# A change to a kernel

A Trainium2 kernel in Tile. Each change is traced through the code before it is run; then its result is given, and at the end why.

## The inputs

From the reference program:

~~~python
D_MODEL = 1024
BATCH = 1
SEQ = 1024
DEPTH = 2
GRID_W = 64
ROPE_THETA = 10000.0
Q_BLOCK = 128
EPS = 1e-6
GQA_HEADS = 8
GQA_KV_HEADS = 2
GQA_GROUP = GQA_HEADS // GQA_KV_HEADS
GQA_HEAD_DIM = D_MODEL // 16
GQA_Q_W = GQA_HEADS * GQA_HEAD_DIM
GQA_KV_W = GQA_KV_HEADS * GQA_HEAD_DIM
MLA_HEADS = 8
MLA_NOPE_DIM = D_MODEL // 16
MLA_ROPE_DIM = D_MODEL // 32
MLA_V_DIM = D_MODEL // 16
MLA_QK_DIM = MLA_NOPE_DIM + MLA_ROPE_DIM
MLA_Q_RANK = (3 * D_MODEL) // 8
MLA_KV_RANK = D_MODEL // 4
MLA_OUT_W = MLA_HEADS * MLA_V_DIM
D_FF = 4 * D_MODEL
SPLIT_SIZES = (GQA_Q_W, GQA_KV_W, GQA_KV_W, MLA_Q_RANK, MLA_KV_RANK, MLA_ROPE_DIM, 2 * D_MODEL)
IN_W = sum(SPLIT_SIZES)
SPLIT_POINTS = [int(v) for v in np.cumsum(SPLIT_SIZES)[:-1]]
kernel_name = "hybrid_gqa_mla_sandwich_encoder"
_drawn_inputs = setup_inputs
def setup_inputs(seed: int = 0) -> dict:
    key = jax.random.key(seed)
    ks = jax.random.split(key, 20)
    f32 = jnp.float32
    def w(k, fan_in, fan_out):
        return jax.random.normal(k, (DEPTH, fan_in, fan_out), f32) * fan_in ** -0.5
    def gain(k, n):
        return 1.0 + 0.05 * jax.random.normal(k, (DEPTH, n), f32)
    return {
        "x": jax.random.normal(ks[0], (BATCH, SEQ, D_MODEL), f32),
        "w_in": w(ks[1], D_MODEL, IN_W),
        "b_gate": 0.1 * jax.random.normal(ks[2], (DEPTH, 2 * D_MODEL), f32),
        "q_norm_g": gain(ks[3], GQA_HEAD_DIM),
        "k_norm_g": gain(ks[4], GQA_HEAD_DIM),
        "q_a_norm_g": gain(ks[5], MLA_Q_RANK),
        "kv_a_norm_g": gain(ks[6], MLA_KV_RANK),
        "w_q_up": w(ks[7], MLA_Q_RANK, MLA_HEADS * MLA_QK_DIM),
        "w_kv_up": w(ks[8], MLA_KV_RANK, MLA_HEADS * (MLA_NOPE_DIM + MLA_V_DIM)),
        "w_branch_a": w(ks[9], GQA_Q_W, D_MODEL),
        "w_branch_b": w(ks[10], MLA_OUT_W, D_MODEL),
        "w_o": w(ks[11], D_MODEL, D_MODEL),
        "w_ffn_up": w(ks[12], D_MODEL, D_FF),
        "w_ffn_down": w(ks[13], D_FF, D_MODEL),
        "pre_mix_g": gain(ks[14], D_MODEL),
        "post_mix_g": gain(ks[15], D_MODEL),
        "pre_ffn_g": gain(ks[16], D_MODEL),
        "post_ffn_g": gain(ks[17], D_MODEL),
    }
def setup_inputs(seed=0):
    import zlib
    import numpy as np
    out = dict(_drawn_inputs(seed))
    spreads = {}
    factors = {'k_norm_g': 2.802, 'q_a_norm_g': 4.168}
    for name, (base, spread) in spreads.items():
        noise = np.random.default_rng([zlib.crc32(name.encode()), seed]).standard_normal(out[name].shape)
        drawn = base * np.exp(spread * noise) if base else spread * noise
        out[name] = __import__('jax').numpy.asarray(drawn.astype(out[name].dtype))
    for name, factor in factors.items():
        out[name] = (out[name] * factor).astype(out[name].dtype)
    return out
~~~

## The kernel

This version passes the check below. Parts that the changes do not touch are left out, as marked.

~~~python
import math
from contextlib import ExitStack
import concourse.bass as bass
import concourse.tile as tile
from concourse import mybir
from concourse.masks import make_identity
from concourse._compat import with_exitstack
F16 = mybir.dt.float16
F32 = mybir.dt.float32
I32 = mybir.dt.int32
AF = mybir.ActivationFunctionType
ALU = mybir.AluOpType
AX = mybir.AxisListType
PSUM = bass.MemoryType.PSUM
DRAM = bass.MemoryType.DRAM
EPS = 1e-6
# ... lines 17 to 19 left out
NM = 30
NPT = 6
NP = 4
NST = 2
NW = 4
# ... lines 25 to 34 left out
):
    nc = tc.nc
    V, S, G, TE, SY = nc.vector, nc.scalar, nc.gpsimd, nc.tensor, nc.sync
    depth = w_in.shape[0]
    D = 1024
    sb = ctx.enter_context(tc.tile_pool(name="sb", bufs=1))
    ps = ctx.enter_context(tc.tile_pool(name="ps", bufs=1, space=PSUM))
    dr = ctx.enter_context(tc.tile_pool(name="dr", bufs=1, space=DRAM))
    cnt = [0]
    def nm(s):
        cnt[0] += 1
        return f"{s}_{cnt[0]}"
    def mt(shape, dt=F16):
        return sb.tile(shape, dt, tag="m", name=nm("m"), bufs=NM)
    def ptt(shape, dt=F16):
        return sb.tile(shape, dt, tag="pt", name=nm("pt"), bufs=NPT)
    def wt(shape, dt=F16):
        return sb.tile(shape, dt, tag="w", name=nm("w"), bufs=NW)
    def wk(shape=(128, 1024), dt=F32):
        return sb.tile(list(shape), dt, tag="p", name=nm("p"), bufs=NP)
    def gt(shape, dt=F32):
# ... lines 56 to 76 stand in the diff
    V.memset(ones, 1.0)
    cosb = sb.tile([128, 8, 32], F32, tag="cosb", name="cosb")
    sinb = sb.tile([128, 8, 32], F32, tag="sinb", name="sinb")
    SY.dma_start(out=cosb, in_=cos_b.rearrange("(b p) d -> p b d", p=128))
    SY.dma_start(out=sinb, in_=sin_b.rearrange("(b p) d -> p b d", p=128))
    def ts(o, i, s1, op0, s2=None, op1=None, e=V):
        if op1 is None:
            e.tensor_scalar(out=o, in0=i, scalar1=s1, scalar2=None, op0=op0)
        else:
            e.tensor_scalar(out=o, in0=i, scalar1=s1, scalar2=s2, op0=op0, op1=op1)
    def tt(o, a, b, op, e=V):
        e.tensor_tensor(out=o, in0=a, in1=b, op=op)
    def mul(o, a, b, e=V):
        tt(o, a, b, ALU.mult, e)
    def sub(o, a, b, e=V):
        tt(o, a, b, ALU.subtract, e)
    def add(o, a, b, e=V):
        tt(o, a, b, ALU.add, e)
    def stt(o, a, s, b, op0, op1):
        V.scalar_tensor_tensor(out=o, in0=a, scalar=s, in1=b, op0=op0, op1=op1)
    def act(o, i, f=AF.Copy, **k):
        S.activation(o, i, f, **k)
    def pow2(b2, n, s, inv):
        t = sm(n, I32)
        ts(t, b2.bitcast(I32), 24, ALU.logical_shift_right)
        if s is not None:
            ts(s.bitcast(I32), t, -8388608.0, ALU.mult, 204.0 * 8388608.0, ALU.add)
        if inv is not None:
            ts(inv.bitcast(I32), t, 8388608.0, ALU.mult, 50.0 * 8388608.0, ALU.add)
    def rsqrt(v, n, scale=None):
# ... lines 107 to 123 left out
        if n == 1:
            ts(p, p, h, ALU.mult, 1.875, ALU.add)
        else:
            mul(p, p, h)
            ts(p, p, 1.875, ALU.add)
        if scale is None:
            mul(y2, y1, p)
        else:
            stt(y2, p, scale, y1, ALU.mult, ALU.mult)
# ... lines 133 to 161 stand in the diff
        res = []
        for _ in wprep_steps(blocks, alloc, res):
            pass
        return res
    def load_gain(gd, n, alloc=mt):
        g = alloc([128, n], F32)
        SY.dma_start(out=g, in_=gd.unsqueeze(0).broadcast_to([128, n]))
        return g
    def gain_b2(g, n, k):
        m, b = sm(), lay(1)
        V.tensor_reduce(out=m, in_=g, axis=AX.X, op=ALU.max, apply_absolute_value=True)
        mul(b, m, m)
        ts(b, b, float(k), ALU.mult)
        return b
    def transposes(src, n, w=128):
        tp = psB()
        for i in range(n):
            TE.transpose(tp[:w, i, :], src[:, i * w : (i + 1) * w], ident)
        return tp
    def utiles():
        return {(kh, th, hl): mt([128, 4, 512]) for th in range(2) for kh in range(2) for hl in range(2)}
    def rstd(srcs, k):
        n = len(srcs)
        ss, v = sm(n), sm(n)
# ... lines 186 to 189 left out
    def prenorm(tb0, xts, uns, g, su, U):
# ... lines 191 to 193 left out
        for i in range(n):
# ... lines 195 to 198 left out
            for kh in range(2):
                tp = transposes(un[:, kh * 512 : (kh + 1) * 512], 4)
# ... lines 201 to 203 left out
    def postnorm(tb0, srcs, g, xsrc, xdst, e):
# ... lines 205 to 210 left out
        for i, t in enumerate(srcs):
            stt(t, t, r[:, i : i + 1], g, ALU.mult, ALU.mult)
            add(t, t, xts[i], e)
            SY.dma_start(out=xdst[(tb0 + i) * 128 : (tb0 + i + 1) * 128, :], in_=t)
        return xts
    def kview(w, k0, nk, c0, n):
        return w[k0 * 128 : (k0 + nk) * 128, c0 : c0 + n].rearrange("(k p) n -> p k n", p=128)
    def mm3(o, lh, ll, rh, rl, first, last):
        TE.matmul(o, lh, rh, start=first, stop=False)
        TE.matmul(o, lh, rl, start=False, stop=False)
        TE.matmul(o, ll, rh, start=False, stop=last)
    x1 = [dr.tile([1024, D], F32, tag=f"x1{i}", name=f"x1{i}") for i in range(depth)]
# ... lines 223 to 229 stand in the diff
        SY.dma_start(out=g2[:, 0, :], in_=q_norm_g[l].unsqueeze(0).broadcast_to([128, 64]))
        SY.dma_start(out=g2[:, 1, :], in_=k_norm_g[l].unsqueeze(0).broadcast_to([128, 64]))
        cs = mt([128, 2, 8, 64], F32)
# ... lines 233 to 243 stand in the diff
            s_ = cs[:, 1].rearrange("p b (a h d) -> p b a h d", a=2, h=2)
            gg = g2[:, i, :].rearrange("p (a h d) -> p a h d", a=2, h=2)
# ... lines 246 to 382 stand in the diff
        TE.transpose(pd[:, :16], bg, ident[:16, :16])
        nbg = sb.tile([128, 16], F32, tag="nbg", name=nm("nbg"), bufs=1)
        V.tensor_copy(out=nbg, in_=pd[:, :16])
        gate_pos = [0]
        gate_live = {}
        NGM = 32 * 24
        def gate_matmuls(n):
            for _ in range(n):
                g, i = divmod(gate_pos[0], 24)
                nb, n2, th = g // 4, g // 2 % 2, g % 2
                wh, wl = wg[nb][0][0], wg[nb][1][0]
# ... lines 394 to 398 left out
                gate_pos[0] += 1
        gate_scale = {}
        def gate_out(g):
            nb, n, th = g // 4, g // 2, g % 2
            if nb not in gate_scale:
                gate_scale[nb] = lay(1)
                mul(gate_scale[nb], wg[nb][2], su_inv)
            e = gt([128, 512])
            act(e, gate_live.pop(g), AF.Identity, scale=gate_scale[nb], bias=nbg[:, n : n + 1])
# ... lines 408 to 414 stand in the diff
                for n in range(2):
                    oo = o[:, n * 512 : (n + 1) * 512]
# ... lines 417 to 422 stand in the diff
                q0 = (qb % 4) * 128
                qh_, ql_ = (QK[qb // 4, hl][:, i, q0 : q0 + 128] for hl in range(2))
                for n in range(2):
                    mm3(o[:, n * 512 : (n + 1) * 512], qh_, ql_, QK[n, 0][:, 2 + i, :], QK[n, 1][:, 2 + i, :], True, True)
            return f
        mla, wcache, prep = {}, {}, {}
        def mla_weights():
            w = []
            yield from wprep_steps([kview(w_kv_up[l], 0, 2, 0, 1024)], wt, w)
            (kvh,), (kvl,), kvinv, f2kv = w
            b2, b3 = sm(), sm()
            mul(b2, f2kv, b2ck)
            tt(b3, b2, b2kr, ALU.max)
# ... lines 436 to 446 stand in the diff
            (h,), (lo,), inv, f2 = w
            b2, s, iq, cq = sm(), lay(1), lay(1), lay(1)
# ... lines 449 to 463 stand in the diff
            qc, th, c0 = (pr % 2) * 192, tb // 4, (tb % 4) * 128
            pd = psD()
            for k in range(3):
                mm3(pd[:, :192], CQ[th, 0][:, k, c0 : c0 + 128], CQ[th, 1][:, k, c0 : c0 + 128],
                    wqh[:, k, qc : qc + 192], wql[:, k, qc : qc + 192], k == 0, k == 2)
            for k in range(2):
                mm3(pd[:, 192:448], CK[0][:, k, tb * 128 : (tb + 1) * 128], CK[1][:, k, tb * 128 : (tb + 1) * 128],
# ... lines 471 to 478 stand in the diff
            qk = w2[:, :384].rearrange("p (i d) -> p i d", d=96)
            act(qk[:, 0:2, :], pd[:, :192].rearrange("p (i d) -> p i d", d=96), AF.Copy, scale=cq)
            kv = pd[:, 192:448].rearrange("p (i d) -> p i d", d=128)
            act(qk[:, 2:4, 0:64], kv[:, :, 0:64], AF.Copy, scale=csk)
            vh = VB[:, 0, tb, :].rearrange("p (i d) -> p i d", d=64)
            act(vh, kv[:, :, 64:128], AF.Copy, scale=csv)
            stt(VB[:, 1, tb, :].rearrange("p (i d) -> p i d", d=64), kv[:, :, 64:128], csv, vh,
                ALU.mult, ALU.subtract)
            for i in range(2):
                ts(qk[:, 2 + i, 64:96], kro[:, tb, :], sk, ALU.mult, 1.0, ALU.mult, G)
            tmp = w2[:, 384:448].rearrange("p (i d) -> p i d", d=32)
            rope_b(qk[:, 0:2, 64:96], qk[:, 0:2, 64:96], tmp, tb, 2, G)
            prep[pr, tb] = qk
        def prep_trans(pr, tb):
            qk = prep.pop((pr, tb))
            QK = mla[pr][0]
            th, c0 = tb // 4, (tb % 4) * 128
            tp = psB()
            for i in range(4):
                TE.transpose(tp[:96, i, :], qk[:, i, :], ident)
            o = QK[th, 0][:, :, c0 : c0 + 128]
            act(o, tp[:96])
            sub(QK[th, 1][:, :, c0 : c0 + 128], tp[:96], o)
        YA = [[mt([128, 2, 1024]) for hl in range(2)] for i in range(2)]
        YB = []
        NU = 128
# ... lines 505 to 511 stand in the diff
            units.append(unit(u))
            pa = psA()
            units[u][0](pa)
            live[u] = pa
        def bias(u):
            nb = sm()
            V.tensor_scalar(out=gt([128, 1024], F16), in0=live[u], scalar1=units[u][1][:, 1:2], scalar2=None,
                            op0=ALU.mult, op1=ALU.min, accum_out=nb)
            live[u] = (live[u], nb)
        def expo(u):
            pa, nb = live[u]
# ... lines 523 to 531 left out
        def trans(u):
            P = live.pop(u)
            g, i, j = u // 4, units[u][7], units[u][8]
            if j == 0:
                PTs[g, i] = [ptt([128, 8, 256]) for hl in range(2)]
            ph, pl = PTs[g, i]
            tps = [transposes(P[:, hf * 512 : (hf + 1) * 512], 4) for hf in range(2)]
            for hf in range(2):
                act(ph[:, hf * 4 : hf * 4 + 4, j * 128 : (j + 1) * 128], tps[hf], AF.Copy, scale=PSC)
            def low():
                for hf in range(2):
                    stt(pl[:, hf * 4 : hf * 4 + 4, j * 128 : (j + 1) * 128], tps[hf], PSC,
                        ph[:, hf * 4 : hf * 4 + 4, j * 128 : (j + 1) * 128], ALU.mult, ALU.subtract)
            return low
        def av_part(g, part, pc):
            for c in range(part * 4, part * 4 + 4):
                for v, p in ((0, 0), (0, 1), (1, 0)):
                    for i in range(2):
                        VT, vc = units[g * 4 + 2 * i][2:4]
                        TE.matmul(pc[64 * i : 64 * i + 64, :256], VT[:, v, c, vc : vc + 64], PTs[g, i][p][:, c, :],
                                  start=(c == 0 and v == 0 and p == 0), stop=(c == 7 and v == 1))
            if part == 1:
                pend.append((g, pc))
        def av_out(g, pc):
            Y, pr, q2 = units[g * 4][4:7]
            o = Y[pr // 2][0][:, pr % 2, q2 * 256 : (q2 + 1) * 256]
# ... lines 558 to 601 stand in the diff
                    av_part(*av.pop(0))
# ... lines 603 to 621 stand in the diff
        sn = sinb[:, tb, :].rearrange("p (a e d) -> p a e d", a=2, e=2)
        for a in range(2):
            for e in range(2):
                mul(tr[:, :, a, e, :], rr[:, :, a, 1 - e, :],
                    sn[:, a, e, :].unsqueeze(1).to_broadcast([128, nh, 8]), e_)
        mul(o, r, cosb[:, tb, :].unsqueeze(1).to_broadcast([128, nh, 32]), e_)
        add(o, o, tmp, e_)
# ... lines 629 to 639 stand in the diff
        for _ in wo_weights(l, 1, wo[1]):
            pass
        ws = []
        for (h, lo, inv, _), iv in zip(mw[0], (ivA, ivB)):
            c = lay(1)
            mul(c, inv, iv)
            ws.append((h, lo, c))
        res = []
        for th in range(2):
            mf = [mt([128, 2, 512], F32) for _ in range(4)]
            ms = sm(8)
            for n in range(8):
# ... lines 652 to 655 left out
                pa = psA()
                for i, Y in ((0, YA), (1, YB)):
                    wh, wl, c = ws[i]
# ... lines 659 to 684 left out
        for tb in range(8):
# ... lines 686 to 705 left out
    def ffn(l, U, su_inv, wup0, wnext, tail):
        NCH = 8
        acc = [None] * 8
        st = {}
        wup, wdn = {0: wup0, 1: [up_weights(l, 1, b, wt) for b in range(2)]}, {}
        wdn[0] = down_weights(l, 0)
        def up(ch):
# ... lines 713 to 741 left out
            HT = [[mt([128, 2, 1024]) for hl in range(2)] for i in range(2)]
# ... lines 743 to 747 left out
        def down(ch):
# ... lines 749 to 754 left out
            for tb in range(8):
                pa = psA()
                for k in range(4):
                    hh, hl = (HT[k // 2][e][:, k % 2, tb * 128 : (tb + 1) * 128] for e in range(2))
# ... lines 759 to 772 left out
        for ch in range(1, NCH):
            up(ch)
            down(ch - 1)
        down(NCH - 1)
    def gain_scale(gd):
        g = load_gain(gd, D)
        b2 = gain_b2(g, D, D)
        s, inv = lay(1), lay(1)
        pow2(b2, 1, s, inv)
# ... lines 782 to 803 stand in the diff
        Uf = utiles()
        wup0 = [up_weights(l, 0, b, mt) for b in range(2)]
        out_proj(l, res, wo, gm, xcur, gp, sf, Uf)
        last = l == depth - 1
        nxt = {}
# ... lines 809 to 815 stand in the diff
            uns = postnorm(tb, a, hold["gpost"], x1[l], x2[l], G if tb < 6 else V)
            if not last:
                prenorm(tb, a, uns, hold["gain"][0], hold["gain"][2], nxt)
        ffn(l, Uf, sf_inv, wup0, ffn_next, tail)
        if not last:
            U, w1 = nxt, hold["w1"]
            _, b2u, su, su_inv = hold["gain"]
        xcur = x2[l]
_INS = ['x', 'w_in', 'b_gate', 'q_norm_g', 'k_norm_g', 'q_a_norm_g', 'kv_a_norm_g',
        'w_q_up', 'w_kv_up', 'w_branch_a', 'w_branch_b', 'w_o', 'w_ffn_up', 'w_ffn_down',
        'pre_mix_g', 'post_mix_g', 'pre_ffn_g', 'post_ffn_g']
def _rope_tables(seq, rot, grid_w=64, theta=10000.0):
# ... lines 828 to 832 left out
    inv = np.float32(theta) ** (-np.arange(0, half, 2, dtype=np.float32) / np.float32(half))
# ... lines 834 to 838 left out
def kernel(**inputs):
# ... lines 840 to 846 left out
    def put(name, a):
        arrays[f"in_{name}_dram"] = a
        args.append(nc.dram_tensor(f"in_{name}_dram", a.shape, _mybir.dt.from_np(a.dtype), kind="ExternalInput").ap())
# ... lines 850 to 852 left out
    cb, sb_ = _rope_tables(1024, 32)
# ... lines 854 to 860 left out
~~~

## The check

Each version is built for the chip and then run in the instruction-level simulator with its race detector on. The run must end, and the outputs must be finite and agree with the reference within bounds. A version can fail by a data race, a semaphore race, a deadlock, NaN or inf, wrong values, a read of memory that it has not written, or a refusal by the build. The simulator fills memory that was never written with NaN and refuses most reads of bytes that still belong to an earlier tile. Tile gives a tile its slot at its first write; tiles of one tag take their slots in the order in which the code first writes them, while other ready work may be reordered; a deadlock over slots is found when the kernel is built.

## Change 1, to the kernel above

~~~diff
--- before.py
+++ after.py
@@ -56,21 +56,20 @@
         return sb.tile(shape, dt, tag="g", name=nm("g"), bufs=NG)
     def sm(n=1, dt=F32):
         if n <= 4:
-            return sb.tile([128, 4], dt, tag="sm", name=nm("sm"), bufs=40)[:, :n]
-        return sb.tile([128, 16], dt, tag="sm16", name=nm("sm16"), bufs=8)[:, :n]
+            return sb.tile([128, 4], dt, tag="sm", name=nm("sm"), bufs=28)[:, :n]
+        return sb.tile([128, 16], dt, tag="sm16", name=nm("sm16"), bufs=7)[:, :n]
     def sc(n=1):
         assert n <= 4
-        return sb.tile([128, 4], F32, tag="sc", name=nm("sc"), bufs=16)[:, :n]
+        return sb.tile([128, 4], F32, tag="sc", name=nm("sc"), bufs=8)[:, :n]
     def lay(n):
-        return sb.tile([128, 4], F32, tag="lay", name=nm("lay"), bufs=48)[:, :n]
+        return sb.tile([128, 4], F32, tag="lay", name=nm("lay"), bufs=32)[:, :n]
     def psA(cols=1024):
         return ps.tile([128, 1024], F32, tag="A", name=nm("A"), bufs=2)[:, :cols]
     def psB():
-        return ps.tile([128, 4, 128], F32, tag="B", name=nm("B"), bufs=2)
+        return ps.tile([128, 4, 128], F32, tag="B", name=nm("B"), bufs=4)
     def psC():
-        return ps.tile([128, 512], F32, tag="C", name=nm("C"), bufs=1)
-    def psD():
-        return ps.tile([128, 512], F32, tag="D", name=nm("D"), bufs=1)
+        return psB().rearrange("p a b -> p (a b)")
+    psD = psC
     ident = sb.tile([128, 128], F32, tag="ident", name="ident")
     make_identity(nc, ident)
     ones = sb.tile([128, 128], F32, tag="ones", name="ones")
@@ -133,29 +132,45 @@
         return y2
     def bcast(ap, n):
         return ap.to_broadcast([128, n])
-    def wprep_steps(blocks, alloc, res):
+    def wprep_steps(blocks, alloc, res, cut=1):
         nb = len(blocks)
-        fs = lay(nb)
-        sts, hs, ls = [], [], []
-        for i, b in enumerate(blocks):
+        hs, ls, parts = [], [], []
+        def flat(t):
+            return t.rearrange("p k n -> p (k n)")
+        fs = sm(nb * cut)
+        sts = []
+        for b in blocks:
             _, nk, n = b.shape
-            st = sb.tile([128, 2048], F32, tag="st", name=nm("st"), bufs=NST)
-            st = st[:, : nk * n].rearrange("p (k n) -> p k n", n=n)
-            SY.dma_start(out=st, in_=b)
+            sts.append(sb.tile([128, 2048], F32, tag="st", name=nm("st"), bufs=NST)[:, : nk * n])
+            SY.dma_start(out=sts[-1].rearrange("p (k n) -> p k n", n=n), in_=b)
+        yield 1
+        for b, st in zip(blocks, sts):
+            _, nk, n = b.shape
             h, lo = alloc([128, nk, n]), alloc([128, nk, n])
-            act(h, st, AF.Square, accum_out=fs[:, i : i + 1])
-            sts.append(st), hs.append(h), ls.append(lo)
-            yield 1
+            hs.append(h), ls.append(lo)
+            m = nk * n // cut
+            for j in range(cut):
+                p = slice(j * m, j * m + m)
+                i = len(parts)
+                parts.append((st[:, p], flat(h)[:, p], flat(lo)[:, p]))
+                act(parts[i][1], parts[i][0], AF.Square, accum_out=fs[:, i : i + 1])
+                yield 1
+        f1 = fs
+        if nb * cut > 1:
+            f1 = sm()
+            V.tensor_reduce(out=f1, in_=fs, axis=AX.X, op=ALU.add)
         pd = psB()[:, 0, :]
-        for i in range(nb):
-            TE.matmul(pd[:, 0:1], ones, fs[:, i : i + 1], start=(i == 0), stop=(i == nb - 1))
+        TE.matmul(pd[:, 0:1], ones, f1, start=True, stop=True)
         f2, s, inv = lay(1), lay(1), lay(1)
         V.tensor_copy(out=f2, in_=pd[:, 0:1])
         pow2(f2, 1, s, inv)
         res += [hs, ls, inv, f2]
         yield 1
-        for st, h, lo in zip(sts, hs, ls):
-            act(h, st, AF.Copy, scale=s)
+        for st, h, lo in parts:
+            if cut > 1:
+                ts(h, st, s, ALU.mult, 1.0, ALU.mult, G)
+            else:
+                act(h, st, AF.Copy, scale=s)
             stt(lo, st, s, h, ALU.mult, ALU.subtract)
             yield 1
     def wprep(blocks, alloc):
@@ -223,7 +238,8 @@
     x2 = [dr.tile([1024, D], F32, tag=f"x2{i}", name=f"x2{i}") for i in range(depth - 1)] + [out]
     gates_d = [dr.tile([16, 128, 1024], F32, tag=f"gd{i}", name=f"gd{i}") for i in range(depth)]
     def mix_weights(l):
-        return [wprep([kview(w_in[l], 0, 8, cb * 256, 256)], wt) for cb in range(2)]
+        w = [[], []]
+        return w, [wprep_steps([kview(w_in[l], 0, 8, c, 256)], wt, r) for c, r in zip((512, 0), w)]
     def mixer(l, U, su_inv, b2u, w1, wnext):
         wi = w_in[l]
         g2 = mt([128, 2, 64], F32)
@@ -233,11 +249,11 @@
         SY.dma_start(out=cs[:, 0], in_=cos_a.rearrange("(b p) d -> p b d", p=128))
         SY.dma_start(out=cs[:, 1], in_=sin_a.rearrange("(b p) d -> p b d", p=128))
         tabs = []
-        sqk, iqk = lay(2), lay(2)
+        sk, iqk = lay(1), lay(1)
+        b2gq, b2gk = (gain_b2(g2[:, i, :], 64, k) for i, k in enumerate((1, 64)))
+        pow2(b2gk, 1, sk, iqk)
+        ts(g2[:, 1, :], g2[:, 1, :], sk, ALU.mult)
         for i in range(2):
-            b2 = gain_b2(g2[:, i, :], 64, 64)
-            pow2(b2, 1, sqk[:, i : i + 1], iqk[:, i : i + 1])
-            ts(g2[:, i, :], g2[:, i, :], sqk[:, i : i + 1], ALU.mult)
             tb_ = mt([128, 2, 8, 64], F32)
             mul(tb_[:, 0], cs[:, 0], g2[:, i, :].unsqueeze(1).to_broadcast([128, 8, 64]))
             o = tb_[:, 1].rearrange("p b (a h d) -> p b a h d", a=2, h=2)
@@ -246,137 +262,169 @@
             for h in range(2):
                 mul(o[:, :, :, h, :], s_[:, :, :, h, :], gg[:, :, 1 - h, :].unsqueeze(1).to_broadcast([128, 8, 2, 16]))
             tabs.append(tb_)
-        kapA = lay(2)
-        mul(kapA[:, 0:1], iqk[:, 0:1], iqk[:, 1:2])
-        ts(kapA[:, 1:2], kapA[:, 0:1], -0.125, ALU.mult)
-        ts(kapA[:, 0:1], kapA[:, 0:1], 0.125, ALU.mult)
-        Q = {}
-        KHH = KLL = VA = None
+        U0 = [[U[k // 4, th, 0] for k in range(8)] for th in range(2)]
+        U1 = [[U[k // 4, th, 1] for k in range(8)] for th in range(2)]
+        def proj(pa, tb, wh, wl):
+            th, c0 = tb // 4, (tb % 4) * 128
+            for k in range(8):
+                mm3(pa, U0[th][k][:, k % 4, c0 : c0 + 128], U1[th][k][:, k % 4, c0 : c0 + 128],
+                    wh(k), wl(k), k == 0, k == 7)
+        def rope_a(z, b_, tab, tbs, nh):
+            q6 = z.rearrange("p t (h a e d) -> p t h a e d", h=nh, a=2, e=2)
+            b6 = b_.rearrange("p t (h a e d) -> p t h a e d", h=nh, a=2, e=2)
+            n = tbs.stop - tbs.start
+            sn = tab[:, 1, tbs, :].rearrange("p t (a e d) -> p t a e d", a=2, e=2)
+            for a in range(2):
+                for e in range(2):
+                    mul(b6[:, :, :, a, e, :], q6[:, :, :, a, 1 - e, :],
+                        sn[:, :, a, e, :].unsqueeze(2).to_broadcast([128, n, nh, 16]), G)
+            q4 = z.rearrange("p t (h d) -> p t h d", d=64)
+            mul(q4, q4, tab[:, 0, tbs, :].unsqueeze(2).to_broadcast([128, n, nh, 64]))
+        def twice(z, b_, nh):
+            qd = gt([128, nh, 2, 64])
+            z, b_ = (t.rearrange("p (h d) -> p h d", d=64) for t in (z, b_))
+            add(qd[:, :, 0, :], z, b_)
+            add(qd[:, :, 1, :], z, b_, G)
+            return qd.rearrange("p h e d -> p (h e d)")
+        (wkvh,), (wkvl,), winv, f2 = w1[0]
+        wq, wkv = [], []
+        steps_q = wprep_steps([kview(wi, 4 * i, 4, 768, 384) for i in range(2)], ptt, wq)
+        steps_kv = wprep_steps([kview(wi, 4 * i, 4, 1152, 288) for i in range(2)], mt, wkv)
+        KHH, KLL = mt([128, 2, 1024]), mt([128, 2, 1024])
+        VA = mt([128, 2, 8, 128])
         ivA = lay(1)
-        wg = []
-        for cb in range(3):
-            (wh,), (wl,), winv, f2 = w1[cb]
-            if cb == 1:
-                wq = wprep([kview(wi, 4 * i, 4, 768, 384) for i in range(2)], ptt)
-            elif cb == 2:
-                wkv = wprep([kview(wi, 4 * i, 4, 1152, 288) for i in range(2)], mt)
-            c = sc()
-            mul(c, winv, su_inv)
-            nh = 4 if cb < 2 else 2
-            n = nh * 64
-            tab = tabs[0] if cb < 2 else tabs[1]
-            if cb < 2:
-                for th in range(2):
-                    Q[cb, th] = mt([128, 4, 512])
-            else:
-                KHH, KLL = mt([128, 2, 1024]), mt([128, 2, 1024])
-                VA = mt([128, 2, 8, 128])
-                b2, sv, cv = sm(), sc(), sc()
-                mul(b2, f2, b2u)
-                pow2(b2, 1, sv, ivA)
-                mul(cv, c, sv)
-            for th in range(2):
-                z, b_ = wk([128, 4, n]), wk([128, 4, n])
-                for t in range(4):
-                    tb, c0 = th * 4 + t, t * 128
-                    pa = psA(256)
-                    for k in range(8):
-                        mm3(pa, U[k // 4, th, 0][:, k % 4, c0 : c0 + 128], U[k // 4, th, 1][:, k % 4, c0 : c0 + 128],
-                            wh[:, k, :], wl[:, k, :], k == 0, k == 7)
-                    act(z[:, t, :], pa[:, :n], AF.Copy, scale=c)
-                    if cb == 2:
-                        act(VA[:, 0, tb, :], pa[:, 128:256], AF.Copy, scale=cv)
-                        stt(VA[:, 1, tb, :], pa[:, 128:256], cv, VA[:, 0, tb, :], ALU.mult, ALU.subtract)
-                hh = 4 * nh
-                act(b_, z, AF.Square)
-                ss, v = sm(hh), sm(hh)
-                V.tensor_reduce(out=ss, in_=b_.rearrange("p t (h d) -> p (t h) d", d=64), axis=AX.X, op=ALU.add)
-                ts(v, ss, 1.0 / 64, ALU.mult, EPS, ALU.add)
-                r = rsqrt(v, hh)
-                q3 = z.rearrange("p t (h d) -> p (t h) d", d=64)
-                mul(q3, q3, r.unsqueeze(2).to_broadcast([128, hh, 64]))
-                q6 = z.rearrange("p t (h a e d) -> p t h a e d", h=nh, a=2, e=2)
-                b6 = b_.rearrange("p t (h a e d) -> p t h a e d", h=nh, a=2, e=2)
-                sn = tab[:, 1, th * 4 : th * 4 + 4, :].rearrange("p t (a e d) -> p t a e d", a=2, e=2)
-                for a in range(2):
-                    for e in range(2):
-                        mul(b6[:, :, :, a, e, :], q6[:, :, :, a, 1 - e, :],
-                            sn[:, :, a, e, :].unsqueeze(2).to_broadcast([128, 4, nh, 16]))
-                q4 = z.rearrange("p t (h d) -> p t h d", d=64)
-                b4 = b_.rearrange("p t (h d) -> p t h d", d=64)
-                mul(q4, q4, tab[:, 0, th * 4 : th * 4 + 4, :].unsqueeze(2).to_broadcast([128, 4, nh, 64]))
-                for t in range(4):
-                    tb, c0 = th * 4 + t, t * 128
-                    qd = gt([128, nh, 2, 64])
-                    add(qd[:, :, 0, :], q4[:, t], b4[:, t])
-                    add(qd[:, :, 1, :], q4[:, t], b4[:, t], G)
-                    tp = transposes(qd.rearrange("p h e d -> p (h e d)"), nh)
-                    if cb < 2:
-                        o = Q[cb, th][:, :, c0 : c0 + 128]
-                        act(o, tp)
-                        sub(o[64:128], tp[64:128], o[64:128])
-                    else:
-                        o = KHH[:, :, tb * 128 : (tb + 1) * 128]
-                        act(o, tp[:, :2, :])
-                        sub(KLL[:, :, tb * 128 : (tb + 1) * 128], tp[:, :2, :], o)
-            if cb == 0:
-                w1.append(wprep([kview(wi, 0, 8, 512, 256)], wt))
-            else:
-                wg.append(wprep([kview(wi, 0, 8, 1440 + (cb - 1) * 256, 256)], wt))
+        c, b2, sv, cv = sc(), sm(), sc(), sc()
+        mul(c, winv, su_inv)
+        mul(b2, f2, b2u)
+        pow2(b2, 1, sv, ivA)
+        mul(cv, c, sv)
+        for th in range(2):
+            z, b_ = wk([128, 4, 128]), wk([128, 4, 128])
+            for t in range(4):
+                tb = th * 4 + t
+                pa = psA(256)
+                proj(pa, tb, lambda k: wkvh[:, k, :], lambda k: wkvl[:, k, :])
+                act(z[:, t, :], pa[:, :128], AF.Copy, scale=c)
+                act(VA[:, 0, tb, :], pa[:, 128:256], AF.Copy, scale=cv)
+                stt(VA[:, 1, tb, :], pa[:, 128:256], cv, VA[:, 0, tb, :], ALU.mult, ALU.subtract)
+            for _ in (steps_q, steps_kv)[th]:
+                pass
+            act(b_, z, AF.Square)
+            ss, v = sm(8), sm(8)
+            V.tensor_reduce(out=ss, in_=b_.rearrange("p t (h d) -> p (t h) d", d=64), axis=AX.X, op=ALU.add)
+            ts(v, ss, 1.0 / 64, ALU.mult, EPS, ALU.add)
+            r = rsqrt(v, 8)
+            q3 = z.rearrange("p t (h d) -> p (t h) d", d=64)
+            mul(q3, q3, r.unsqueeze(2).to_broadcast([128, 8, 64]))
+            rope_a(z, b_, tabs[1], slice(th * 4, th * 4 + 4), 2)
+            for t in range(4):
+                tb = th * 4 + t
+                tp = transposes(twice(z[:, t], b_[:, t], 2), 2)
+                o = KHH[:, :, tb * 128 : (tb + 1) * 128]
+                act(o, tp[:, :2, :])
+                sub(KLL[:, :, tb * 128 : (tb + 1) * 128], tp[:, :2, :], o)
         gqk = mt([128, 640], F32)
         SY.dma_start(out=gqk[:, :384], in_=q_a_norm_g[l].unsqueeze(0).broadcast_to([128, 384]))
         SY.dma_start(out=gqk[:, 384:], in_=kv_a_norm_g[l].unsqueeze(0).broadcast_to([128, 256]))
         b2cq, b2ck = gain_b2(gqk[:, :384], 384, 384), gain_b2(gqk[:, 384:], 256, 256)
-        scq, icq, sck, ick = lay(1), lay(1), lay(1), lay(1)
-        pow2(b2cq, 1, scq, icq)
-        pow2(b2ck, 1, sck, ick)
-        qh, ql, qinv, _ = wq
+        qh, ql, qinv, f2q = wq
         kh_, kl_, kinv, f2kr = wkv
-        b2kr = lay(1)
+        b2kr, icq, ick = lay(1), lay(1), lay(1)
+        c2, cs2, b2, s = sc(2), sc(2), sm(2), sm(2)
         mul(b2kr, f2kr, b2u)
-        c2, cs2 = sc(2), sc(2)
-        mul(c2[:, 0:1], qinv, su_inv)
-        mul(c2[:, 1:2], kinv, su_inv)
-        mul(cs2[:, 0:1], c2[:, 0:1], scq)
-        mul(cs2[:, 1:2], c2[:, 1:2], sck)
+        for i, (g_, f2, inv, ic, k) in enumerate(((b2cq, f2q, qinv, icq, 384), (b2ck, f2kr, kinv, ick, 256))):
+            mul(b2[:, i : i + 1], f2, b2u)
+            mul(b2[:, i : i + 1], b2[:, i : i + 1], g_)
+            ts(b2[:, i : i + 1], b2[:, i : i + 1], 1.0 / k, ALU.mult)
+            pow2(b2[:, i : i + 1], 1, s[:, i : i + 1], ic)
+            mul(c2[:, i : i + 1], inv, su_inv)
+        mul(cs2, c2, s)
         CQ = {(th, hl): mt([128, 3, 512]) for th in range(2) for hl in range(2)}
         CK = [mt([128, 2, 1024]) for hl in range(2)]
         kro = sb.tile([128, 8, 32], F32, tag="kro", name=nm("kro"))
-        for th in range(2):
-            cns = []
-            ss, v = sm(8), sm(8)
-            for t in range(4):
-                tb, c0 = th * 4 + t, t * 128
-                pa = psA()
-                for k in range(8):
-                    uh = U[k // 4, th, 0][:, k % 4, c0 : c0 + 128]
-                    ul = U[k // 4, th, 1][:, k % 4, c0 : c0 + 128]
-                    mm3(pa[:, :384], uh, ul, qh[k // 4][:, k % 4, :], ql[k // 4][:, k % 4, :], k == 0, k == 7)
-                    mm3(pa[:, 512:800], uh, ul, kh_[k // 4][:, k % 4, :], kl_[k // 4][:, k % 4, :], k == 0, k == 7)
-                cn = wk()
-                cns.append(cn)
-                act(cn[:, 704:960], pa[:, 512:768], AF.Square, scale=c2[:, 1:2], accum_out=ss[:, 4 + t : 5 + t])
-                act(cn[:, :384], pa[:, :384], AF.Square, scale=c2[:, 0:1], accum_out=ss[:, t : t + 1])
-                ts(cn[:, :384], pa[:, :384], cs2[:, 0:1], ALU.mult)
-                act(cn[:, 384:640], pa[:, 512:768], AF.Copy, scale=cs2[:, 1:2])
-                act(cn[:, 640:672], pa[:, 768:800], AF.Copy, scale=c2[:, 1:2])
-                rope_b(kro[:, tb, :].unsqueeze(1), cn[:, 640:672].unsqueeze(1), cn[:, 672:704].unsqueeze(1), tb, 1, G)
-            ts(v[:, 0:4], ss[:, 0:4], 1.0 / 384, ALU.mult, EPS, ALU.add)
-            ts(v[:, 4:8], ss[:, 4:8], 1.0 / 256, ALU.mult, EPS, ALU.add)
-            r = rsqrt(v, 8)
-            for t in range(4):
-                tb, c0 = th * 4 + t, t * 128
-                cn = cns[t]
-                stt(cn[:, :384], cn[:, :384], r[:, t : t + 1], gqk[:, :384], ALU.mult, ALU.mult)
-                stt(cn[:, 384:640], cn[:, 384:640], r[:, 4 + t : 5 + t], gqk[:, 384:], ALU.mult, ALU.mult)
-                tp = transposes(cn[:, :384], 3)
-                o = CQ[th, 0][:, :, c0 : c0 + 128]
-                act(o, tp[:, :3, :])
-                sub(CQ[th, 1][:, :, c0 : c0 + 128], tp[:, :3, :], o)
-                tp = transposes(cn[:, 384:640], 2)
-                o = CK[0][:, :, tb * 128 : (tb + 1) * 128]
-                act(o, tp[:, :2, :])
-                sub(CK[1][:, :, tb * 128 : (tb + 1) * 128], tp[:, :2, :], o)
+        ssc = sm(16)
+        for tb in range(8):
+            th, c0 = tb // 4, (tb % 4) * 128
+            pa = psA()
+            proj(pa[:, :384], tb, lambda k: qh[k // 4][:, k % 4, :], lambda k: ql[k // 4][:, k % 4, :])
+            proj(pa[:, 512:800], tb, lambda k: kh_[k // 4][:, k % 4, :], lambda k: kl_[k // 4][:, k % 4, :])
+            cn = wk()
+            stt(cn[:, :384], pa[:, :384], cs2[:, 0:1], gqk[:, :384], ALU.mult, ALU.mult)
+            stt(cn[:, 384:640], pa[:, 512:768], cs2[:, 1:2], gqk[:, 384:], ALU.mult, ALU.mult)
+            act(cn[:, 640:672], pa[:, 768:800], AF.Copy, scale=c2[:, 1:2])
+            sq = gt([128, 1024], F16)
+            act(sq[:, :384], pa[:, :384], AF.Square, scale=c2[:, 0:1], accum_out=ssc[:, tb : tb + 1])
+            act(sq[:, 384:640], pa[:, 512:768], AF.Square, scale=c2[:, 1:2], accum_out=ssc[:, 8 + tb : 9 + tb])
+            rope_b(kro[:, tb, :].unsqueeze(1), cn[:, 640:672].unsqueeze(1), cn[:, 672:704].unsqueeze(1), tb, 1, G)
+            for o0, n, dst in ((0, 3, [CQ[th, hl][:, :, c0 : c0 + 128] for hl in range(2)]),
+                               (384, 2, [CK[hl][:, :, tb * 128 : (tb + 1) * 128] for hl in range(2)])):
+                tp = transposes(cn[:, o0 : o0 + n * 128], n)
+                act(dst[0], tp[:, :n, :])
+                sub(dst[1], tp[:, :n, :], dst[0])
+        vc = sm(16)
+        ts(vc[:, :8], ssc[:, :8], 1.0 / 384, ALU.mult, EPS, ALU.add)
+        ts(vc[:, 8:], ssc[:, 8:], 1.0 / 256, ALU.mult, EPS, ALU.add)
+        rc = sb.tile([128, 16], F32, tag="rc", name=nm("rc"))
+        rsc = sb.tile([128, 4, 8], F32, tag="rsc", name=nm("rsc"))
+        V.tensor_copy(out=rc, in_=rsqrt(vc, 16))
+        Q, wg, q_live, q_c, q_ss = {}, [], {}, {}, {}
+        kq = sb.tile([128, 2, 2, 16, 2], F32, tag="kq", name=nm("kq"))
+        def q_mm(cb, tb):
+            (wh,), (wl,), inv, f2 = w1[1 + cb]
+            if tb == 0:
+                Q[cb, 0], Q[cb, 1] = mt([128, 4, 512]), mt([128, 4, 512])
+                b2, s, iq = sm(), sm(), lay(1)
+                mul(b2, f2, b2u)
+                mul(b2, b2, b2gq)
+                pow2(b2, 1, s, iq)
+                c, cz, kp = lay(1), lay(1), lay(1)
+                mul(c, inv, su_inv)
+                mul(cz, c, s)
+                mul(kp, iq, iqk)
+                ts(kp, kp, 0.125, ALU.mult)
+                q_c[cb] = c, cz, kp
+            pa = psB().rearrange("p a b -> p (a b)")[:, :256]
+            proj(pa, tb, lambda k: wh[:, k, :], lambda k: wl[:, k, :])
+            q_live[cb, tb] = pa
+        def q_evac(cb, tb):
+            pa = q_live[cb, tb]
+            c, cz, _ = q_c[cb]
+            if tb % 4 == 0:
+                q_ss[cb, tb // 4] = sm(16)
+            zz = gt([128, 2, 1, 256])
+            z, b_ = zz[:, 0], zz[:, 1]
+            act(b_[:, 0, :], pa, AF.Square, scale=c)
+            act(z[:, 0, :], pa, AF.Copy, scale=cz)
+            V.tensor_reduce(out=q_ss[cb, tb // 4][:, (tb % 4) * 4 : (tb % 4) * 4 + 4],
+                            in_=b_[:, 0, :].rearrange("p (h d) -> p h d", d=64), axis=AX.X, op=ALU.add)
+            rope_a(z, b_, tabs[0], slice(tb, tb + 1), 4)
+            q_live[cb, tb] = twice(z[:, 0], b_[:, 0], 4)
+        def q_trans(cb, tb):
+            c0 = (tb % 4) * 128
+            tp = transposes(q_live.pop((cb, tb)), 4)
+            o = Q[cb, tb // 4][:, :, c0 : c0 + 128]
+            act(o, tp)
+            sub(o[64:128], tp[64:128], o[64:128])
+        def q_kappa(cb, th):
+            v = sm(16)
+            ts(v, q_ss.pop((cb, th)), 1.0 / 64, ALU.mult, EPS, ALU.add)
+            r = rsqrt(v, 16)
+            ts(kq[:, cb, th, :, 0], r, q_c[cb][2], ALU.mult)
+            ts(kq[:, cb, th, :, 1], kq[:, cb, th, :, 0], -1.0, ALU.mult)
+        def in_weights(c, res):
+            return wprep_steps([kview(wi, 0, 8, c, 256)], wt, res)
+        for tb in range(8):
+            q_mm(0, tb)
+            q_evac(0, tb)
+            q_trans(0, tb)
+            if tb % 4 == 3:
+                q_kappa(0, tb // 4)
+        w1.append([])
+        for _ in in_weights(256, w1[2]):
+            pass
+        wg.append([])
+        for _ in in_weights(1440, wg[0]):
+            pass
         bg = gt([16, 128])
         SY.dma_start(out=bg, in_=b_gate[l].rearrange("(n p) -> n p", p=128))
         pd = psD()
@@ -408,7 +456,7 @@
             SY.dma_start(out=gates_d[l][n, :, th * 512 : (th + 1) * 512], in_=e)
         def gate_weights(nb):
             wg.append([])
-            yield from wprep_steps([kview(wi, 0, 8, 1440 + nb * 256, 256)], wt, wg[nb])
+            yield from in_weights(1440 + nb * 256, wg[nb])
         def qkA(h, qb):
             def f(o):
                 st = Q[h // 4, qb // 4][:, h % 4, (qb % 4) * 128 : (qb % 4 + 1) * 128]
@@ -417,6 +465,8 @@
                     TE.matmul(oo, st, KHH[:, h // 4, n * 512 : (n + 1) * 512], start=True, stop=False)
                     TE.matmul(oo, st, KLL[:, h // 4, n * 512 : (n + 1) * 512], start=False, stop=True)
             return f
+        def kapA(h, qb):
+            return kq[:, h // 4, qb // 4, (qb % 4) * 4 + h % 4, :]
         def qkB(pr, i, qb):
             def f(o):
                 QK = mla[pr][0]
@@ -436,11 +486,11 @@
             sk, ik, sv, iv = lay(1), lay(1), lay(1), lay(1)
             pow2(b3, 1, sk, ik)
             pow2(b2, 1, sv, iv)
-            ckv, csk, csv = lay(1), lay(1), lay(1)
+            ckv = lay(1)
             mul(ckv, kvinv, ick)
-            mul(csk, ckv, sk)
-            mul(csv, ckv, sv)
-            wcache["kv"] = (kvh, kvl, sk, ik, csk, csv, iv)
+            for i, s in ((2, sk), (3, sv)):
+                ts(rsc[:, i, :], rc[:, 8:], ckv, ALU.mult, s, ALU.mult)
+            wcache["kv"] = (kvh, kvl, sk, ik, iv)
         def mla_qweights(i):
             w = []
             yield from wprep_steps([kview(w_q_up[l], 0, 3, i * 384, 384)], wt, w)
@@ -449,15 +499,15 @@
             mul(b2, f2, b2cq)
             pow2(b2, 1, s, iq)
             mul(cq, inv, icq)
-            mul(cq, cq, s)
+            ts(rsc[:, i, :], rc[:, :8], cq, ALU.mult, s, ALU.mult)
             kap = lay(2)
             mul(kap[:, 0:1], iq, wcache["kv"][3])
             ts(kap[:, 1:2], kap[:, 0:1], -1.0 / math.sqrt(96.0), ALU.mult)
             ts(kap[:, 0:1], kap[:, 0:1], 1.0 / math.sqrt(96.0), ALU.mult)
-            wcache["q", i] = (h, lo, cq, kap)
+            wcache["q", i] = (h, lo, kap)
         def prep_mm(pr, tb):
             kvh, kvl = wcache["kv"][:2]
-            wqh, wql, _, kap = wcache["q", pr // 2]
+            wqh, wql, kap = wcache["q", pr // 2]
             if tb == 0:
                 QK = {(th, hl): mt([96, 4, 512]) for th in range(2) for hl in range(2)}
                 mla[pr] = (QK, mt([128, 2, 8, 128]), kap)
@@ -471,8 +521,8 @@
                     kvh[:, k, pr * 256 : (pr + 1) * 256], kvl[:, k, pr * 256 : (pr + 1) * 256], k == 0, k == 1)
             prep[pr, tb] = pd
         def prep_evac(pr, tb):
-            _, _, sk, _, csk, csv, _ = wcache["kv"]
-            cq = wcache["q", pr // 2][2]
+            sk = wcache["kv"][2]
+            cq, csk, csv = (rsc[:, i, tb : tb + 1] for i in (pr // 2, 2, 3))
             VB = mla[pr][1]
             pd = prep[pr, tb]
             w2 = gt([128, 512])
@@ -505,7 +555,7 @@
         def unit(u):
             pr, q2, i, j = u // 16 % 4, u // 4 % 4, u // 2 % 2, u % 2
             if u < 64:
-                return qkA(2 * pr + i, 2 * q2 + j), kapA, VA, (pr // 2) * 64, YA, pr, q2, i, j
+                return qkA(2 * pr + i, 2 * q2 + j), kapA(2 * pr + i, 2 * q2 + j), VA, (pr // 2) * 64, YA, pr, q2, i, j
             return qkB(pr, i, 2 * q2 + j), mla[pr][2], mla[pr][1], i * 64, YB, pr, q2, i, j
         units, live, PTs, av, pend = [], {}, {}, [], []
         def scores(u):
@@ -558,44 +608,47 @@
             act(o, pc[:, :256], AF.Copy, scale=1.0 / PSC)
             stt(Y[pr // 2][1][:, pr % 2, q2 * 256 : (q2 + 1) * 256], pc[:, :256], 1.0 / PSC, o,
                 ALU.mult, ALU.subtract)
-        GS, TS = 47, 3
+        GS, TS, NQ = 46, 3, 8
+        WN, CUT, ADV = (80, 106, 106), (2, 2, 2), 2
         preps = {}
         for pr, s0 in ((0, 53), (1, 66), (2, 82), (3, 98)):
             for tb in range(8):
                 preps[s0 + tb] = (pr, tb)
-        wtasks = {43: mla_weights, 48: lambda: mla_qweights(0), 76: lambda: mla_qweights(1), 107: wnext}
-        for nb in range(2, 8):
-            wtasks[(nb - 1) * 96 * GS // NGM + 1] = lambda nb=nb: gate_weights(nb)
+        wtasks = {42: mla_weights, 46: lambda: mla_qweights(0), 75: lambda: mla_qweights(1), }
+        for nb in range(1, 8):
+            wtasks[NQ + (nb - 1) * 96 * (GS - NQ) // NGM] = lambda nb=nb: gate_weights(nb)
         running = []
         with tc.manual_schedule(engines=ENGINES):
             scores(0)
             for s_ in range(NU + TS + 2):
-                want = min(NGM, NGM * (s_ + 1) // GS) - gate_pos[0]
+                want = min(NGM, max(0, NGM * (s_ + 1 - NQ) // (GS - NQ))) - gate_pos[0]
                 left = 24 - gate_pos[0] % 24
                 ended = None
                 if 0 < left <= want:
                     ended = gate_pos[0] // 24
                     gate_matmuls(left)
                     want -= left
-                low = trans(s_ - TS) if 0 <= s_ - TS < NU else None
+                if ended is not None:
+                    gate_out(ended)
                 if s_ < NU:
                     bias(s_)
+                if s_ - 1 in preps:
+                    prep_evac(*preps[s_ - 1])
+                if 0 <= s_ - 1 < 8:
+                    q_evac(1, s_ - 1)
+                if s_ - 3 in (3, 7):
+                    q_kappa(1, (s_ - 3) // 4)
+                low = trans(s_ - TS) if 0 <= s_ - TS < NU else None
+                if low:
+                    low()
                 if 0 <= s_ - 1 < NU:
                     norm(s_ - 1)
-                if low:
-                    low()
-                if ended is not None:
-                    gate_out(ended)
                 while pend:
                     av_out(*pend.pop())
-                if s_ - 1 in preps:
-                    prep_evac(*preps[s_ - 1])
                 if s_ < NU:
                     expo(s_)
                 if s_ + 1 < NU:
                     scores(s_ + 1)
-                if s_ - 2 in preps:
-                    prep_trans(*preps[s_ - 2])
                 if s_ == 63:
                     YB += [[mt([128, 2, 1024]) for hl in range(2)] for i in range(2)]
                 if av:
@@ -603,19 +656,27 @@
                 if low and (s_ - TS) % 4 == 3:
                     pc = psC()
                     av += [((s_ - TS) // 4, part, pc) for part in range(2)]
+                if s_ - 2 in preps:
+                    prep_trans(*preps[s_ - 2])
+                if 0 <= s_ - 2 < 8:
+                    q_trans(1, s_ - 2)
                 gate_matmuls(want)
+                if s_ < 8:
+                    q_mm(1, s_)
                 if s_ in preps:
                     prep_mm(*preps[s_])
                 if s_ in wtasks:
                     running.append(wtasks[s_]())
-                if running and next(running[0], 0) == 0:
-                    running.pop(0)
+                running += [wnext[i](CUT[i]) for i in range(3) if s_ == WN[i]]
+                for _ in range(ADV if s_ > WN[1] else 1):
+                    if running and next(running[0], 0) == 0:
+                        running.pop(0)
             while pend:
                 av_out(*pend.pop())
             for r in running:
                 for _ in r:
                     pass
-        return YA, ivA, YB, wcache["kv"][6]
+        return YA, ivA, YB, wcache["kv"][4]
     def rope_b(o, r, tmp, tb, nh, e_=V):
         rr = r.rearrange("p h (a e d) -> p h a e d", a=2, e=2)
         tr = tmp.rearrange("p h (a e d) -> p h a e d", a=2, e=2)
@@ -629,11 +690,10 @@
     def mid_weights(l, hold):
         ws, wo = [[], []], [[]]
         hold["mid"] = (ws, wo)
-        for i, w in enumerate((w_branch_a, w_branch_b)):
-            yield from wprep_steps([kview(w[l], 2 * i, 2, 0, 1024) for i in range(2)], mt, ws[i])
-        yield from wo_weights(l, 0, wo[0])
-    def wo_weights(l, n, res):
-        return wprep_steps([kview(w_o[l], 4 * i, 4, n * 512, 512) for i in range(2)], (wt, ptt)[n], res)
+        return [lambda cut, w=w, r=r: wprep_steps([kview(w[l], 2 * i, 2, 0, 1024) for i in range(2)], mt, r, cut)
+                for w, r in ((w_branch_a, ws[0]), (w_branch_b, ws[1]))] + [lambda cut: wo_weights(l, 0, wo[0], cut)]
+    def wo_weights(l, n, res, cut=1):
+        return wprep_steps([kview(w_o[l], 4 * i, 4, n * 512, 512) for i in range(2)], (wt, ptt)[n], res, cut)
     def branches(l, YA, ivA, YB, ivB, mw):
         wo = mw[1]
         wo.append([])
@@ -782,22 +842,21 @@
         return g, b2, s, inv
     g, b2u, su, su_inv = gain_scale(pre_mix_g[0])
     U = utiles()
-    w1 = None
+    w1, w1s = mix_weights(0)
     for t4 in range(2):
         xts = []
         for tb in range(t4 * 4, t4 * 4 + 4):
             xt = wk()
             SY.dma_start(out=xt, in_=x[0, tb * 128 : (tb + 1) * 128, :])
             xts.append(xt)
-        if w1 is None:
-            w1 = mix_weights(0)
+        next(w1s[t4])
         prenorm(t4 * 4, xts, xts, g, su, U)
+        for _ in w1s[t4]:
+            pass
     xcur = x[0]
     for l in range(depth):
         hold = {}
-        def mid(l=l, hold=hold):
-            return mid_weights(l, hold)
-        YA, ivA, YB, ivB = mixer(l, U, su_inv, b2u, w1, mid)
+        YA, ivA, YB, ivB = mixer(l, U, su_inv, b2u, w1, mid_weights(l, hold))
         res, wo = branches(l, YA, ivA, YB, ivB, hold["mid"])
         gp, _, sf, sf_inv = gain_scale(pre_ffn_g[l])
         gm = load_gain(post_mix_g[l], D)
@@ -809,7 +868,10 @@
         def ffn_next(l=l, last=last, hold=hold, nxt=nxt):
             hold["gpost"] = load_gain(post_ffn_g[l], D)
             if not last:
-                hold["w1"] = mix_weights(l + 1)
+                hold["w1"], w1s = mix_weights(l + 1)
+                for w in w1s:
+                    for _ in w:
+                        pass
                 hold["gain"] = gain_scale(pre_mix_g[l + 1])
                 nxt.update(utiles())
         def tail(tb, a, l=l, last=last, hold=hold, nxt=nxt):
~~~

### Trace

1. The diff, hunk by hunk.
 - Pools: `sm` 40→28, `sm16` 8→7, `sc` 16→8, `lay` 48→32. PSUM tags C and D fold into B, now 4 buffers.
 - `wprep_steps`: all DMAs come first with one yield, then Square with `accum_out`, one ones-matmul, and an optional `cut` whose scaling runs on GpSimd.
 - `mix_weights` returns generators.
 - The tables leave the q gain unscaled. K/V projection, the MLA down-projection and q are rewritten; `rc`, `rsc`, `kq` are new tiles.
 - `gate_weights` now covers nb=1..7. `kapA` becomes a function. The `mla_*` scales move into `rsc`.
 - Main loop: GS=46, NQ=8, new task keys, a new order inside a trip, ADV.
 - `mid_weights`, `wo_weights` and the driver follow.

2. PSUM space. A takes 2 × 4 KiB = 4 banks, B takes 4 × 2 KiB = 4 banks, 8 in all, which is the size the Trainium skill gives. Can B run out in a trip? At `trans` the possible holders are an open gate group, `pc` of the running `av`, and two `tps`: four. `q_live` and `prep` banks are read by `q_evac` and `prep_evac`, which stand before `trans`. `low()` frees `tps` before `q_trans`, `q_mm` and `prep_mm`. The printed lines stay within 4.

3. Algebra of q. `act(z[:, 0, :], pa, AF.Copy, scale=cz)` stores c·s·q. `kp` is iq·iqk·0.125 and `q_kappa` multiplies by the row's r. Column `(tb % 4) * 4 + h` written in `q_ss` is the column `(qb % 4) * 4 + h % 4` read by `kapA`. Query tokens lie on partitions in both, so the per-partition scalar fits. `kq[..., 1]` is the negative, as `bias` needs with `ALU.min`. This closes.

4. Who writes `kq` for cb=1? Units with h≥4 begin at u=32. `q_kappa(1, 0)` runs at s_=6 and `q_kappa(1, 1)` at s_=10. `q_ss[1, 1]` is filled by `q_evac` at s_=5..8. Both finish long before s_=31, when `scores(32)` is traced, and `bias(32)` follows at s_=32.

5. Algebra of MLA. CQ holds raw·g·c2·s. `rsc[:, i, :]` = rc·inv·icq·s, where icq is 1/s of the raw scale, so `prep_evac` gives the normalised value times the new scale. Columns `rc[:, :8]` and `rc[:, 8:]` match `ssc[:, tb]` and `ssc[:, 8 + tb]`. Both pointer scalars in that `ts` are fp32, and so of the same dtype, as the Trainium skill wants for two [P,1] scalars in one Vector instruction. This closes.

6. New GpSimd operands: `rope_a` multiplies z into b_, `twice` adds, and the `cut` scaling reads `st`. All are SBUF; no PSUM view is passed to G.

7. Yields of `wprep_steps` for one block and cut=1. `yield 1` after the DMAs (Y1); `act(parts[i][1], parts[i][0], AF.Square, ...)` then `yield 1` (Y2); `res += [hs, ls, inv, f2]` then `yield 1` (Y3); `act(h, st, AF.Copy, scale=s)` and `stt(lo, ...)` then `yield 1` (Y4). The fifth `next` returns 0 and pops. At Y3 the result list is visible, yet h holds squares and lo has no write at all. Both get their real contents only at Y4.

8. Task start keys: `NQ + (nb - 1) * 96 * (GS - NQ) // NGM` = 8 + (nb−1)·3648//768, which gives 8, 12, 17, 22, 27, 31, 36 for nb=1..7. Up to s_=106 one advance is made per trip.
 - nb=1: Y1..Y4 at 8, 9, 10, 11; popped at 12.
 - nb=2: appended at 12, but that trip's advance is the pop of nb=1; Y1..Y4 at 13..16, popped at 17.
 - nb=3: 18..21, popped at 22.
 - nb=4: 23..26, popped at 27.
 - nb=5: 28..31, popped at 32.
 - nb=6: 33..36. nb=7: 38..41.

9. When does the gate reach each block? Position after trip s_ is 768·(s_−7)//38.
 - nb=1 (96): s_=12 gives 101; weights ready at 11.
 - nb=2 (192): s_=17 gives 202; ready at 16.
 - nb=3 (288): s_=22 gives 303; ready at 21.
 - nb=4 (384): s_=26 gives exactly 384, so the first read is at 27; ready at 26.
 - nb=5 (480): s_=30 gives 464, s_=31 gives 485.

10. Does Y4 of nb=5 precede the read at s_=31? At that trip want=21 and left=24−8=16, so `gate_matmuls(left)` ends group 19 at 480 and `gate_matmuls(want)` issues 5 more. For them g=20, nb=20//4=5, and `wh, wl = wg[nb][0][0], wg[nb][1][0]` succeeds because Y3 ran at s_=30. In the loop body `gate_matmuls(want)` stands above `if running and next(running[0], 0) == 0`, so Y4 of s_=31 is traced afterwards. The suspicion does not close: these matmuls take wh as the squared weights and, if wl is among their operands, a tile without any write.

11. The operand order of the 24 matmuls is in lines 394–398, left out. A group has 24 matmuls over 8 k-blocks. If the three products go k by k, wl is used within the first 5; if they go product by product, only wh may be. Either way the operand is not the weight.

12. The same happens again. nb=6 (576): s_=36 gives 585, and Y4 is at 36, after the read. nb=7 (672): s_=41 gives 687, and Y4 is at 41, after the read. Tile's dependencies follow traced order, so they preserve the early read instead of repairing it.

13. Remaining places, briefly. `mla_weights` is appended at 42 and `mla_qweights(0)` at 46; nb=7 pops at 42. `mla_weights` has one block and ends its yields at 46, pops at 47; `mla_qweights(0)` runs 48..51, with its scales written when the generator is resumed at 52. `prep_mm` starts at 53, so this is in time. `mla_qweights(1)` at 75 is ready before 98 and before 82. The `sm16` peak inside `rsqrt` lies in lines left out.

14. Weighing. The early reads of gate blocks 5, 6 and 7 are fixed by counting and hold on every schedule. The low half of the weights has then never been written, so an unwritten read is the expected first symptom; should the hidden order postpone wl past the fifth matmul, the squared high half would give wrong gates instead. A deadlock in `sm16` is only possible. The forecast is a failure by a read of memory not yet written.

Verdict before the run: it reads memory that it has not written, or goes out of bounds (chance of passing: 8 in 100).

### Result

The version read memory that it had not written, or went out of bounds.

~~~text
RuntimeError: Attempt to read data for sbuf tensor w_742_4056 (id: 542) accessed memory that's potentially conflicting with
  - w_614_3364 (line 52, id: 456)
~~~

## Trying a fix

Steps 8 to 10 found it. w_742_4056 is likely block 5's low half, read at trip 31 before its fourth advance writes it, in a slot still carrying w_614_3364; line 52 is that tile's. Popping wastes a trip; continuing the advance also cures step 12's blocks 6 and 7.

~~~diff
--- before.py
+++ after.py
@@ -670,5 +670,5 @@
                 running += [wnext[i](CUT[i]) for i in range(3) if s_ == WN[i]]
                 for _ in range(ADV if s_ > WN[1] else 1):
-                    if running and next(running[0], 0) == 0:
+                    while running and next(running[0], 0) == 0:
                         running.pop(0)
             while pend:
~~~

A finished task no longer consumes an advance, so blocks 5, 6 and 7 make their fourth advance at trips 30, 34 and 39, before first reads at 31, 36 and 41. Their second advances, at 28, 32 and 37, follow the last reads of blocks 3, 4 and 5 at 26, 31 and 36, so four w slots suffice. The MLA and output weights shift slightly earlier, also after their slots' last uses. The remaining risk is a fault in the attention or in omitted lines that the first one hid. Chance of passing: 82 in 100.

The patched version passed the check.

The run confirms that letting a pop continue to the next task closes the fault, and that no second one stands behind it in the check; the patched version was not run on a chip. The patch cures the fault: the last advances now precede the first reads. Nothing of the change is given up.

## Why change 1 failed

Tile draws its dependencies in the order in which the code writes the accesses, so a read traced before the tile's first write is not made to wait for it, and meets bytes that still belong to the slot's earlier tile.

Before the change the same `if` was safe: three yields, starts at 6, 12, 18, 24, 30, 36, so each generator ended before the next.

On a chip (not run) the failing version's matmuls would use stale low halves and squared high halves: wrong gates, by the code.

The trace in hindsight. The forecast before the run was right and so was its cause. Step 10 decided it, on the counts of steps 7 to 9. One number is false: step 12, "s_=36 gives 585"; 768·29 = 22272, divided by 38 gives 586. The crossing of 576 in that trip stands. Step 11 rested on left-out lines: the order of the 24 matmuls. Step 14 is therefore wrong that an order which postpones wl past the fifth matmul would give wrong gates instead: trip 36 issues ten matmuls of nb=6 and trip 41 fifteen of nb=7 before their Y4, so only an order that postpones wl past the fifteenth avoids the unwritten read. Step 14 left a deadlock in `sm16` possible; the patched version keeps those pool sizes and builds, which settles it.

To carry over. Where a change adds a yield to generators that are advanced once per trip, or moves their starts or the reads of their results, recount start, last advance and pop for each one in the queue, the trip lost to the pop included, against the trip and the line at which its result is first read.
